# A change to a kernel

A Trainium2 kernel in Tile. Each change is traced through the code before it is run; then its result is given, and at the end why.

## The inputs

From the reference program:

~~~python
D_MODEL = 1024
BATCH = 1
SEQ = 256
DEPTH = 2
DEC_BATCH = 1
DEC_SEQ = 1024
PAST_LEN = 512
GRID_W = 64
MIX_W = D_MODEL
ATT_W = MIX_W // 2
SSM_W = MIX_W - ATT_W
N_HEADS = 4
D_V = ATT_W // N_HEADS
D_SUB = D_V // 2
ROPE_AXIS = D_SUB // 2
ROPE_THETA = 10000.0
Q_BLOCK = 128
SSM_CH = 16
SSM_GROUPS = SSM_W // SSM_CH
SSM_P = 64
D_FF = 2 * D_MODEL
CONV_W = 3
N_MOD = 6
EPS = 1e-6
kernel_name = 'hybrid_diffattn_s5_dit_step'
~~~

The reference program's inputs, by name, type and shape:

~~~text
x_prompt: float32 [1, 256, 1024]
x_sample: float32 [1, 1024, 1024]
cache_k: float32 [1, 2, 512, 4, 2, 64]
cache_v: float32 [1, 2, 512, 4, 128]
state_ssm: float32 [1, 2, 2, 32, 64, 2]
c: float32 [1, 1024]
c_ctx: float32 [1024]
w_mod: float32 [2, 1024, 6144]
b_mod: float32 [2, 6144]
g_norm1: float32 [2, 1024]
w_in: float32 [2, 1024, 2048]
q_norm: float32 [2, 64]
k_norm: float32 [2, 64]
lambda_q1: float32 [2, 64]
lambda_k1: float32 [2, 64]
lambda_q2: float32 [2, 64]
lambda_k2: float32 [2, 64]
subln_g: float32 [2, 128]
ssm_lambda_re: float32 [2, 2, 32, 64]
ssm_lambda_im: float32 [2, 2, 32, 64]
ssm_log_step: float32 [2, 2, 32]
ssm_b_re: float32 [2, 2, 32, 64, 16]
ssm_b_im: float32 [2, 2, 32, 64, 16]
ssm_c_re: float32 [2, 2, 32, 16, 64]
ssm_c_im: float32 [2, 2, 32, 16, 64]
ssm_d: float32 [2, 512]
w_glu: float32 [2, 512, 512]
b_glu: float32 [2, 512]
w_out: float32 [2, 1024, 1024]
g_norm2: float32 [2, 1024]
w_up: float32 [2, 1024, 4096]
conv_w: float32 [2, 3, 4096]
conv_b: float32 [2, 4096]
w_down: float32 [2, 2048, 1024]
~~~

## The kernel

This version passes the check below. Parts that the changes do not touch are left out, as marked.

~~~python
import contextlib
import itertools
import math
from contextlib import ExitStack
import concourse.bass as bass
import concourse.tile as tile
from concourse import mybir
from concourse._compat import with_exitstack
from concourse.masks import make_identity
F32 = mybir.dt.float32
F32R = mybir.dt.float32r
I32 = mybir.dt.int32
AF = mybir.ActivationFunctionType
ALU = mybir.AluOpType
AX = mybir.AxisListType
PSUM = bass.MemoryType.PSUM
DRAM = bass.MemoryType.DRAM
P = 128
D = 1024
KT = 8
NL = 1024
NC = 256
N = NL + NC
CH = ((0, 512, 0), (512, 512, 0), (1024, 256, 1))
GR = ((1, 2), (0,))
GC = ((512, N), (0, 512))
DEPTH = 2
H = 4
FF = 2048
EPS = 1e-6
# ... lines 31 to 37 stand in the diff
        dst = TAPS[name]
        nc.sync.dma_start(dst, ap.bitcast(F32) if ap.dtype == F32R else ap)
def dram(ap, off, pat):
    return bass.AP(tensor=ap.tensor, offset=ap.offset + off, ap=pat)
def f32(ap):
    return ap.bitcast(F32)
class with_bufs:
    def __init__(self, pool, **bufs):
        self.pool, self.bufs = pool, bufs
    def tile(self, shape, dt, tag, name, bufs=None):
        return self.pool.tile(shape, dt, tag=tag, bufs=bufs or self.bufs[tag], name=name)
class Carve:
    def __init__(self, get, size):
        self.get, self.size, self.cur, self.used, self.tags = get, size, None, 0, {}
    def tile(self, shape, dt, tag, bufs, name):
        n = math.prod(shape[1:])
        if tag not in self.tags:
            if self.cur is None or self.used + n > self.size:
                self.cur, self.used = self.get(), 0
            self.tags[tag] = self.cur[:, self.used:self.used + n]
            self.used += n
        ap = self.tags[tag] if dt == F32 else self.tags[tag].bitcast(dt)
        dims = "abcd"[:len(shape) - 1]
        if len(dims) == 1:
            return ap
        return ap.rearrange(f"p ({' '.join(dims)}) -> p {' '.join(dims)}", **dict(zip(dims, shape[1:])))
class Kern:
    def __init__(self, ctx, tc, a):
        self.tc, self.nc, self.a = tc, tc.nc, a
        self.ctx = ctx
        pool = lambda name, bufs, **kw: ctx.enter_context(tc.tile_pool(name=name, bufs=bufs, **kw))
        self.cst = pool("cst", 1)
        self.dp = pool("dp", 1, space=DRAM)
        self.psp, self.ptags, self.alias = None, {}, {}
        self.wp = pool("wp", 8)
        self.ap_ = pool("ap", 16)
        self.nm = 0
    def name(self, s):
        self.nm += 1
        return f"{s}_{self.nm}"
    def psum(self, alias=None, **tags):
        st = ExitStack()
        old = self.psp, self.ptags, self.alias
        self.psp = st.enter_context(self.tc.tile_pool(name=self.name("ps"), bufs=1, space=PSUM, reuse_waits="tile"))
        self.ptags, self.alias = tags, alias or {}
        def restore():
            self.psp, self.ptags, self.alias = old
        st.callback(restore)
        return st
    def bank(self, s="b"):
        tag = self.alias.get(s, s if s in self.ptags else "b")
        return self.psp.tile([P, 512], F32, tag=tag, bufs=self.ptags[tag], name=self.name(s))
    def A(self, s, dt=F32, pool=None, tag="A", cols=N):
        return (pool or self.ap_).tile([P, cols], dt, tag=tag, name=self.name(s))
    def raw(self, s="raw"):
        return self.wp.tile([P, 1024], F32, tag="raw", bufs=3, name=self.name(s))
    def split(self, src, eng_hi="act", eng_lo="pool", n=1024):
        nc = self.nc
        hi = self.wp.tile([P, 1024], F32R, tag="w", name=self.name("wh"))
        lo = self.wp.tile([P, 1024], F32R, tag="w", name=self.name("wl"))
        if eng_hi == "act":
            nc.scalar.copy(hi[:, :n], src[:, :n])
        else:
            nc.vector.tensor_copy(hi[:, :n], src[:, :n])
        if eng_lo == "pool":
            nc.gpsimd.tensor_tensor(lo[:, :n], src[:, :n], f32(hi)[:, :n], op=ALU.subtract)
        else:
            nc.vector.tensor_tensor(lo[:, :n], src[:, :n], f32(hi)[:, :n], op=ALU.subtract)
        return hi, lo
# ... lines 107 to 120 left out
    def sincos(self, pool, sn, cs, ang, n, tag):
# ... lines 122 to 128 left out
        v.tensor_scalar(k, k, MAGIC, None, op0=ALU.subtract)
# ... lines 130 to 137 left out
        v.scalar_tensor_tensor(sn, sn, 1.0, r, op0=ALU.add, op1=ALU.mult)
        v.tensor_scalar(cs, z, -1.0 / 3628800, None, op0=ALU.mult)
        for c in (1.0 / 40320, -1.0 / 720, 1.0 / 24, -0.5):
            v.scalar_tensor_tensor(cs, cs, c, z, op0=ALU.add, op1=ALU.mult)
        v.tensor_scalar(cs, cs, 1.0, None, op0=ALU.add)
        for _ in range(2):
# ... lines 144 to 162 stand in the diff
        make_identity(nc, self.ident)
        self.ones = cst.tile([P, 1], F32, name="ones")
        nc.vector.memset(self.ones, 1.0)
        self.zero = cst.tile([P, 1], F32, name="zero")
        nc.vector.memset(self.zero, 0.0)
        self.mhalf = cst.tile([P, 1], F32, name="mhalf")
        nc.vector.memset(self.mhalf, -0.5)
    def setup(self):
        nc, a, cst = self.nc, self.a, self.cst
        t = self.A("vab")
# ... lines 173 to 178 left out
        for nm, r0, n in (("g_norm1", 0, 8), ("g_norm2", 8, 8), ("b_mod", 16, 48), ("b_glu", 64, 4), ("conv_b", 68, 32)):
            nc.sync.dma_start(va[r0:r0 + n], row(a[nm]))
        nc.sync.dma_start(vb[0:96], a["conv_w"].rearrange("l w (r c) -> (w r) l c", c=P))
        nc.sync.dma_start(vb[96:97], row(a["subln_g"]))
        pb = self.bank()
        for l in range(DEPTH):
            nc.tensor.transpose(pb[:, l * P:(l + 1) * P], va[:, l], self.ident)
            nc.tensor.transpose(pb[:, (2 + l) * P:(3 + l) * P], vb[:, l], self.ident)
        V = cst.tile([P, 4, P], F32, name="V")
        nc.vector.tensor_copy(V, pb.rearrange("p (a b) -> p a b", a=4))
        self.VA, self.VB = [V[:, 0], V[:, 1]], [V[:, 2], V[:, 3]]
        tiles = lambda nm, n: [cst.tile([P, n, 2], F32, name=f"{nm}{l}") for l in range(DEPTH)]
        self.mod, self.A1, self.A2 = tiles("mod", 48), tiles("A1_", 8), tiles("A2_", 8)
# ... lines 192 to 196 left out
    def lambdas(self):
        nc, a, cst = self.nc, self.a, self.cst
# ... lines 199 to 207 left out
        self.nlam = cst.tile([P, 2], F32, name="nlam")
        self.subg = cst.tile([P, 2], F32, name="subg")
# ... lines 210 to 214 left out
    def mods(self, l, rounds):
        nc = self.nc
        for r in rounds:
            pb = self.bank("mod")
# ... lines 219 to 248 left out
        ss, sq = self.cst.tile([P, 10], F32, name="ss"), self.A("sq")
        xs, xp = a["x_sample"], a["x_prompt"]
# ... lines 251 to 272 left out
            t = self.wp.tile([P, 1024], F32, tag="raw", bufs=3, name=self.name("yn"))
# ... lines 274 to 287 left out
    def norm(self, pool, x, gr, A, B, hh, hl, tags=("T",), r=None):
        nc, v = self.nc, self.nc.vector
        c0, c1 = GC[gr]
# ... lines 291 to 304 left out
        rb = []
# ... lines 306 to 325 left out
    def column_sums(self, sq):
        ms, n = self.bank("ms"), sq.shape[1] // P
        for i in range(n):
            self.nc.tensor.matmul(ms[:, i:i + 1], sq[:, i * P:(i + 1) * P], self.ones, start=True, stop=True)
        return ms[:, 0:n]
# ... lines 331 to 334 left out
    def mm(self, wh, wl, wcol, kts, rh, rl, banks, gr=None, first=True, last=True):
        nc = self.nc
        for gr in (0, 1) if gr is None else (gr,):
            for n, (wk, k) in enumerate(kts):
                for p, (w, r) in enumerate(((wh, rh), (wh, rl), (wl, rh))):
                    for j in GR[gr]:
                        c0, cw, _ = CH[j]
                        nc.tensor.matmul(banks[j][:, 0:cw], w[:, wcol(wk):wcol(wk) + P], r[k][:, c0:c0 + cw],
                                         start=first and n == 0 and p == 0, stop=last and n == len(kts) - 1 and p == 2)
# ... lines 344 to 351 left out
        for _ in norm:
# ... lines 353 to 358 left out
    def wtile(self, w, col, kts=KT, row=0):
        t = self.raw()
        self.last_w = self.nc.sync.dma_start(t.rearrange("p (k c) -> p k c", k=kts),
                               w[row:row + kts * P, col:col + 1024 // kts].rearrange("(k p) c -> p k c", p=P))
        return t
# ... lines 364 to 456 left out
    def s5_setup(self, dst, tmp):
# ... lines 458 to 465 left out
        pb = self.bank("s5t")
        idm = self.ident[0:M, 0:M]
        st = ld[0:M, 256:512].rearrange("r (p e) -> r p e", e=2)
        for i, src in enumerate((ld[0:M, 0:128], ld[0:M, 128:256], st[:, :, 0], st[:, :, 1])):
# ... lines 470 to 473 left out
        for l, S in enumerate(dst):
# ... lines 475 to 530 left out
        for l, S in enumerate(dst):
# ... lines 532 to 553 left out
            Y, X = S["Y"], S["X"]
# ... lines 555 to 571 left out
        S, tiles = {}, []
# ... lines 573 to 583 left out
    def s5(self, pool, l, S, u_d, y_d, kt_d, new_ssm):
# ... lines 585 to 590 left out
        LE, LW, Bb, X, Y, mu, h0, h0s = (S[k] for k in ("LE", "LW", "Bb", "X", "Y", "mu", "h0", "h0s"))
# ... lines 592 to 684 left out
        def states(pr, E, WT, TP, U, tb, dec):
            Z, Q = t("Z", (2, 2, 160), 1), t("Q", (2, 2, 160), 1)
# ... lines 687 to 721 left out
            nc.scalar.copy(Hs[:, :, 1, 32], h0s[:, 1, gp])
            return Hs
        def outputs(pr, Hs, E, WT, TP, U, tb, dec):
            py = self.bank("y")
            for j in range(2):
                o = slice(j * 160, (j + 1) * 160)
# ... lines 728 to 731 left out
            nc.scalar.copy(ys, py[:, 0:320].rearrange("p (j c) -> p j c", j=2))
            for j in range(2):
                o = (2 * pr + j) * 16 * N
                nc.sync.dma_start(dram(y_d, o, [[128, 8], [N, 16], [1, 128]]), ys[:, j, 0:128])
                nc.sync.dma_start(dram(y_d, o + NL, [[32, 8], [N, 16], [1, 32]]), ys[:, j, 128:160])
        p = kernels(0, *prep(0))
        yield
        for pr in range(16):
            Hs = states(pr, *p)
            yield
            nxt = prep(pr + 1) if pr < 15 else None
            yield
            outputs(pr, Hs, *p)
            yield
            if nxt:
# ... lines 747 to 753 stand in the diff
            zm = self.A("z")
            nc.sync.dma_start(zm[:, 0:NL].rearrange("p (t c) -> p t c", t=8), dram(y_d, m * P * N + 896, [[N, P], [-128, 8], [1, 128]]))
            nc.sync.dma_start(zm[:, NL:N].rearrange("p (t c) -> p t c", t=8), dram(y_d, m * P * N + NL + 224, [[N, P], [-32, 8], [1, 32]]))
            nc.scalar.activation(zm, zm, AF.Gelu_apprx_tanh)
            h, lo = self.A("zh", F32R), self.A("zl", F32R)
            v.tensor_copy(h, zm)
            v.tensor_tensor(lo, zm, f32(h), op=ALU.subtract)
            z.append(zm)
            zh.append(h)
            zl.append(lo)
            yield
# ... lines 765 to 830 stand in the diff
                 "v": lambda h: a["cache_v"][0, l, :, h].rearrange("(i p) d -> p i d", p=P)}
        def load(src, n):
            t = pool.tile([P, 512], F32, tag="nat", bufs=3, name=self.name("nat"))
            nc.sync.dma_start(t[:, 0:n * P].rearrange("p (i c) -> p i c", c=P), src)
            return t
        def tr(t, n):
# ... lines 837 to 859 stand in the diff
            g.tensor_tensor(r2[0:64, o], x[64:128], f32(r2)[64:128, o], op=ALU.subtract)
        class Head:
# ... lines 862 to 868 stand in the diff
            s.VX = pool.tile([P, 512], F32, tag="vx", bufs=2, name=self.name("vx"))
            qt = lambda n: self.wp.tile([P, 1024], F32R, tag="w", name=self.name(n))
# ... lines 871 to 1012 stand in the diff
        nc, v = self.nc, self.nc.vector
        w = [self.VB[l][:, i * 32 + m:i * 32 + m + 1] for i in range(3)]
        for j, (c0, cw, s) in enumerate(CH):
            nc.scalar.activation(z[:, c0:c0 + cw], b[j][:, 0:cw], AF.Identity, bias=self.VA[l][:, 68 + m:69 + m], scale=w[1])
        def add(o0, n, bk, i0, wt):
            v.scalar_tensor_tensor(z[:, o0:o0 + n], b[bk][:, i0:i0 + n], wt, z[:, o0:o0 + n], op0=ALU.mult, op1=ALU.add)
# ... lines 1019 to 1030 left out
    def ffn(self, pool, l, x, hh, hl, norm, after):
        nc, v = self.nc, self.nc.vector
        def make(m):
            return self.split(self.wtile(self.a["w_up"][l], m * P)) + ({},)
        def use(m, st, gr):
            wh, wl, b = st
            b.update(self.banks("up", gr))
# ... lines 1038 to 1060 left out
        PR = dict(pool=pool, tag="PR")
        first = []
        ms = (16, 0, 17)
        self.staggered(3, lambda i: make(ms[i]), lambda i, st, gr: use(ms[i], st, gr) or (gr and first.append(st)), norm)
        prev = None
        for g in range(8):
# ... lines 1067 to 1076 left out
            if g < 7:
                prev = cur
        W = [[wdown(g, dq) for dq in range(2)] for g in (6, 7)]
        for gr in range(2):
# ... lines 1081 to 1093 left out
def tile_backbone(ctx: ExitStack, tc: tile.TileContext, a: dict, outs: list):
    nc = tc.nc
    y_prompt, y_sample, new_k, new_v, new_ssm = outs
    K = Kern(ctx, tc, a)
    SQ = [K.dp.tile([N, 512], F32, name=f"{s}_d{l}") for l in range(DEPTH) for s in "qkv"]
    region = lambda nm, **kw: tc.tile_pool(name=nm, bufs=1, reuse_waits="tile", **kw)
    x_d = [K.dp.tile([KT, P, N], F32, name=f"x_d{l}") for l in range(DEPTH)]
# ... lines 1101 to 1103 left out
    R = r3.enter_context(region("r3"))
    X = lambda: [R.tile([P, N], F32, tag="X", bufs=8, name=K.name("x")) for _ in range(KT)]
    x = X()
    RT = with_bufs(R, T=3, PR=4)
    ps = K.psum(b=8)
    K.constants()
    K.setup()
    ss = K.load_x(x)
    get = lambda pool: lambda n, nm: pool.tile([P, n], F32, tag=nm, bufs=1, name=K.name(nm))
    S0, _ = K.s5_views(get(R1P))
    S1, tiles1 = K.s5_views(lambda n, nm: K.A(nm))
    setup = K.s5_setup((S0, S1), Carve(lambda: K.A("s5w"), N))
    next(setup)
    for _ in K.mods(0, [0]):
        pass
    r = K.rms(ss, 10)
    next(setup, None)
    s5_d = K.dp.tile([P, sum(n for _, n in tiles1)], F32, name="s5_d")
# ... lines 1122 to 1125 left out
    K.lambdas()
    n1 = lambda gr, l, r=None: K.norm(RT, x, gr, K.A1[l], K.mod[l][:, 0:8, :], hh, hl, r=r)
    hh, hl = [], []
    for _ in n1(0, 0, r[:, 4:10]):
        pass
    for l in range(DEPTH):
# ... lines 1132 to 1138 stand in the diff
            for d in range(KT):
                nc.sync.dma_start(x_d[l][d], x[d])
        r3.close()
        if l:
            r1p = ExitStack()
            R1P = r1p.enter_context(region(f"r1p_{l}"))
            S0, tiles = K.s5_views(get(R1P))
            o = 0
            for t, n in tiles:
                nc.gpsimd.dma_start(t[:, 0:n], s5_d[:, o:o + n])
                o += n
        K.tabp = r1p.enter_context(region(f"r1q_{l}"))
        tables = K.rope_tables(K.tabp, l, "k", nc.gpsimd)
        ps.close()
        with region(f"r1_{l}") as R1, K.psum(b=3, si=2, y=1, kt=1, mod=1, alias=dict(ct="kt", wt="kt")):
            if True:
                weave(K.qkv(R1, l, hh, hl, tables, q_d, k_d, v_d, new_k, new_v), 30,
                      (K.s5(R1, l, S0, u_d, y_d, kt_d, new_ssm), 65, 26),
# ... lines 1157 to 1164 stand in the diff
        R = r3.enter_context(region(f"r3_{l}"))
        RT = with_bufs(R, T=3, PR=4)
        for _ in range(4):
            K.A("pr", pool=RT, tag="PR")
        X = lambda: [R.tile([P, N], F32, tag="X", bufs=8, name=K.name("x")) for _ in range(KT)]
# ... lines 1170 to 1187 stand in the diff
        hh, hl = [], []
        after = n1(0, l + 1) if l + 1 < DEPTH else K.store_x(x, y_prompt, y_sample, 0)
        K.ffn(RT, l, x, h2, l2, g1, after)
        for _ in after:
            pass
    for _ in K.store_x(x, y_prompt, y_sample, 1):
        pass
    ps.close()
    r3.close()
def weave(main, n, *others):
    done = [0] * len(others)
    for i in range(n):
        for j, (g, steps, over) in enumerate(others):
            while done[j] < min(steps, -(-(i + 1) * steps // over)):
                next(g, None)
                done[j] += 1
        next(main, None)
    for g in (main,) + tuple(o[0] for o in others):
        for _ in g:
            pass
def rope_constants():
    import numpy as np
    n = np.arange(NL)
    inv = (1.0 / (np.float32(10000.0) ** (np.arange(16, dtype=np.float32) / np.float32(16)))).astype(np.float32)
    out = np.zeros((NL, 2, 2, 2, 16), np.float32)
# ... lines 1213 to 1235 left out
~~~

## The check

Each version is built for the chip and then run in the instruction-level simulator with its race detector on. The run must end, and the outputs must be finite and agree with the reference within bounds. A version can fail by a data race, a semaphore race, a deadlock, NaN or inf, wrong values, a read of memory that it has not written, or a refusal by the build. The simulator fills memory that was never written with NaN and refuses most reads of bytes that still belong to an earlier tile. Tile gives a tile its slot at its first write; tiles of one tag take their slots in the order in which the code first writes them, while other ready work may be reordered; a deadlock over slots is found when the kernel is built.

## Change 1, to the kernel above

~~~diff
--- before.py
+++ after.py
@@ -31,7 +31,12 @@
 MAGIC = 12582912.0
 TAPS = None
 E0B = 5
-ATT_ORDER = (0, 1, 2, 3, 8, 9, 4, 5, 6, 7)
+FPOS = True
+LAG = 1
+BGS = ((0, 1, 4, 5, 8, 9, 12, 13), (0, 4, 8, 12), (0, 4, 8, 12), (0, 3, 4, 7, 8, 10, 11, 12, 14, 1), ())
+LATE, CUT = True, 4
+PLAN = ({2: "c", 3: "c", 4: "c", 5: "c", 6: "p", 7: "p", 10: "p", 11: "p", 14: "p", 15: "p"},) + 2 * ({2: "p", 3: "p", 4: "c", 5: "c", 6: "c", 7: "pfc", 9: "f", 10: "p", 11: "p", 13: "f", 14: "p", 15: "f"},) + ({4: "c", 5: "c", 6: "c", 7: "fc", 9: "f", 13: "f", 15: "f"}, {0: "f", 1: "f"})
+CTX_AT, FIN_AT, RA, AVN, AVK, PIPE = 2, 2, 3, (1,1,1), 0, False
 TCKW = dict(schedule_with_timeline_sim=True)
 def tap(nc, name, ap):
     if TAPS is not None and name in TAPS:
@@ -144,19 +149,32 @@
             v.tensor_tensor(z, sn, sn, op=ALU.mult)
             v.scalar_tensor_tensor(sn, sn, 2.0, cs, op0=ALU.mult, op1=ALU.mult)
             v.tensor_scalar(cs, z, -2.0, 1.0, op0=ALU.mult, op1=ALU.add)
-    def rsqrt(self, pool, v, n, tag, eng="pool"):
+    def rsqrt(self, pool, v, n, tag, eng="dve"):
+        y = pool.tile([P, 10], F32, tag=f"{tag}y", bufs=2, name=self.name(tag))[:, 0:n]
+        for _ in self.rsqrt_steps(pool, y, v, n, tag, eng):
+            pass
+        return y
+    def rsqrt_steps(self, pool, y, v, n, tag, eng="dve"):
         nc = self.nc
-        t = lambda s: pool.tile([P, 10], F32, tag=f"{tag}{s}", bufs=2, name=self.name(tag))[:, 0:n]
-        y, w = t("y"), t("w")
-        if eng == "pool":
-            nc.gpsimd.tensor_tensor(y, v, self.mhalf[:, 0:1].to_broadcast([P, n]), op=ALU.pow)
+        w = pool.tile([P, 10], F32, tag=f"{tag}w", bufs=2, name=self.name(tag))[:, 0:n]
+        steps = 1
+        if eng == "dve":
+            i = pool.tile([P, 10], I32, tag=f"{tag}i", bufs=2, name=self.name(tag))[:, 0:n]
+            nc.vector.tensor_scalar(i, v.bitcast(I32), 1, None, op0=ALU.logical_shift_right)
+            yield
+            nc.vector.tensor_scalar(y.bitcast(I32), i, -1.0, 1597463007.0, op0=ALU.mult, op1=ALU.add)
+            yield
+            steps = 3
         else:
             nc.scalar.activation(w, v, AF.Sqrt)
             nc.vector.reciprocal(y, w)
-        nc.vector.tensor_tensor(w, y, y, op=ALU.mult)
-        nc.vector.scalar_tensor_tensor(w, w, -0.5, v, op0=ALU.mult, op1=ALU.mult)
-        nc.vector.scalar_tensor_tensor(y, w, 1.5, y, op0=ALU.add, op1=ALU.mult)
-        return y
+        for _ in range(steps):
+            nc.vector.tensor_tensor(w, y, y, op=ALU.mult)
+            yield
+            nc.vector.scalar_tensor_tensor(w, w, -0.5, v, op0=ALU.mult, op1=ALU.mult)
+            yield
+            nc.vector.scalar_tensor_tensor(y, w, 1.5, y, op0=ALU.add, op1=ALU.mult)
+            yield
     def constants(self):
         nc, cst = self.nc, self.cst
         self.ident = cst.tile([P, P], F32, name="ident")
@@ -747,7 +765,7 @@
                 p = kernels(pr + 1, *nxt)
             yield
         nc.sync.dma_start(dram(new_ssm, l * 8192, [[2, 128], [256, 32], [1, 2]]), FS)
-    def glu(self, pool, l, y_d, o_d):
+    def glu(self, pool, l, y_d, o_d, out):
         nc, v = self.nc, self.nc.vector
         z, zh, zl = [], [], []
         for m in range(4):
@@ -765,66 +783,75 @@
         for m2 in range(2):
             wh, wl = self.split(self.wtile(self.a["w_glu"][l], m2 * 256, kts=4))
             for m in (2 * m2, 2 * m2 + 1):
-                big = self.psp.tile([P, 1024], F32, tag="S2", bufs=2, name=self.name("glu"))
-                b = [big[:, 0:512], big[:, 512:1024], self.bank("glu")]
+                b = [self.bank("glu") for _ in CH]
                 self.mm(wh, wl, lambda k: k * 256 + (m % 2) * P, [(k, k) for k in range(4)], zh, zl, b)
                 for j, (c0, cw, s) in enumerate(CH):
                     sg = pool.tile([P, 512], F32, tag="at", bufs=3, name=self.name("sg"))
                     nc.scalar.activation(sg[:, 0:cw], b[j][:, 0:cw], AF.Sigmoid, bias=self.VA[l][:, 64 + m:65 + m])
                     v.tensor_tensor(z[m][:, c0:c0 + cw], sg[:, 0:cw], z[m][:, c0:c0 + cw], op=ALU.mult)
-                nc.sync.dma_start(o_d[m], z[m])
-                yield
-    def exps(self, pool, banks, e0):
+                nc.sync.dma_start(o_d[:, m // 2, m % 2], z[m][:, 0:512])
+                yield
+        S = [self.A("o", F32R) for _ in range(5)]
+        for m in range(4):
+            h1, l1, h2, l2 = S[m][:, 0:512], S[m][:, 512:1024], S[m][:, 1024:1280], S[4][:, m * 256:(m + 1) * 256]
+            for h, lo, c in ((h1, l1, slice(512, 1024)), (h2, l2, slice(1024, N))):
+                nc.scalar.copy(h, z[m][:, c])
+                v.tensor_tensor(lo, z[m][:, c], f32(h), op=ALU.subtract)
+            out.append({1: (h1, l1), 2: (h2, l2)})
+            yield
+    def w_ssm(self, l, x_d, o_d, og, spare):
         nc, v = self.nc, self.nc.vector
-        s = lambda tag, n: pool.tile([P, n], F32, tag=tag, bufs=4, name=self.name(tag))
-        e1 = pool.tile([P, 1536], F32, tag="e1", bufs=2, name=self.name("e1"))
-        rs = s("rs", 2)
-        for i, (bs, e) in enumerate(zip(banks, (e0, e1))):
-            two = len(bs) > 1
-            bs = list(enumerate(bs))[::-1]
-            mx, ac = s("mx", 3), s("ac", 2) if two else rs[:, i:i + 1]
-            for j, (b, c0, w) in bs:
-                v.tensor_reduce(mx[:, j:j + 1], b, axis=AX.X, op=ALU.max, negate=True)
-            if two:
-                v.tensor_tensor(mx[:, 2:3], mx[:, 0:1], mx[:, 1:2], op=ALU.min)
-            for j, (b, c0, w) in bs:
-                nc.scalar.activation(e[:, c0:c0 + w], b, AF.Exp, bias=mx[:, 2:3] if two else mx[:, 0:1], accum_out=ac[:, j:j + 1])
-            if two:
-                v.tensor_tensor(rs[:, i:i + 1], ac[:, 0:1], ac[:, 1:2], op=ALU.add)
-        return e1, rs
-    def combine(self, pool, l, e0, e1, rs, nk, r0):
-        nc, v = self.nc, self.nc.vector
-        cf = pool.tile([P, 2], F32, tag="cf", bufs=4, name=self.name("cf"))
-        v.reciprocal(cf[:, 0:1], rs[:, 1:2])
-        v.scalar_tensor_tensor(cf[:, 1:2], rs[:, 0:1], self.nlam[:, l:l + 1], cf[:, 0:1], op0=ALU.mult, op1=ALU.mult)
-        for c0 in range(0, nk, 512):
-            c = slice(c0, min(c0 + 512, nk))
-            v.scalar_tensor_tensor(e0[:, c], e1[:, c], cf[:, 1:2], e0[:, c], op0=ALU.mult, op1=ALU.add)
-        nc.gpsimd.tensor_copy(r0, rs[:, 0:1])
-    def av(self, pool, es, vs, out):
-        nc = self.nc
-        po = self.bank("av")
-        nkt = len(vs)
-        def turn(kp):
-            pb = self.bank("aT")
-            for k2 in range(2):
-                for qi in range(2):
-                    k = 2 * kp + k2
-                    o = k2 * 256 + qi * P
-                    nc.tensor.transpose(pb[:, o:o + P], es[qi][:, k * P:(k + 1) * P], self.ident)
-            at = pool.tile([P, 512], F32, tag="at", bufs=3, name=self.name("at"))
-            nc.scalar.copy(at, pb)
-            return at
-        nxt = turn(0)
-        for kp in range(nkt // 2):
-            at, nxt = nxt, turn(kp + 1) if kp + 1 < nkt // 2 else None
-            for k2 in range(2):
-                k = 2 * kp + k2
-                nc.tensor.matmul(po[:, 0:256], vs[k], at[:, k2 * 256:(k2 + 1) * 256], start=k == 0, stop=k == nkt - 1)
-            if kp == nkt // 4 - 1:
-                yield
-        nc.scalar.copy(out, po[:, 0:256])
-    def attention(self, pool, l, q_d, k_d, v_d, oh, ol, glu):
+        ds = [(gr, d) for gr in range(2) for d in range(KT)]
+        def load_w(d):
+            nc.sync.dma_start(w.rearrange("p (k c) -> p k c", k=4),
+                              self.a["w_out"][l, 512:D, d * P:(d + 1) * P].rearrange("(k p) c -> p k c", p=P))
+        def load_x(gr, d):
+            nc.sync.dma_start(x[:, 0:GC[gr][1] - GC[gr][0]], x_d[d][:, GC[gr][0]:GC[gr][1]])
+        def split():
+            v.tensor_copy(hl[:, 0:512], w)
+            v.tensor_tensor(hl[:, 512:1024], w, f32(hl)[:, 0:512], op=ALU.subtract)
+        hl, t1, t2 = (self.raw(n) for n in ("wo", "ws", "xs"))
+        hl = hl.bitcast(F32R)
+        w, x, spare[:] = t1[:, 0:512], t2[:, 0:768], (t1[:, 512:1024], t2[:, 768:1024])
+        load_w(0)
+        yield
+        split()
+        for n, (gr, d) in enumerate(ds):
+            if n + 1 < len(ds):
+                load_w(ds[n + 1][1])
+            load_x(gr, d)
+            if gr and not d:
+                og, ts = [], []
+                yield
+                for _ in range(2):
+                    ts.append(self.wp.tile([P, 1024], F32, tag="w", name=self.name("os")))
+                    nc.sync.dma_start(ts[-1].rearrange("p (m c) -> p m c", m=2), o_d[:, len(ts) - 1])
+                yield
+                for t in ts:
+                    yield
+                    for m in range(2):
+                        S, src = self.A("o", F32R), t[:, m * 512:(m + 1) * 512]
+                        nc.scalar.copy(S[:, 0:512], src)
+                        nc.gpsimd.tensor_tensor(S[:, 512:1024], src, f32(S)[:, 0:512], op=ALU.subtract)
+                        og.append({0: (S[:, 0:512], S[:, 512:1024])})
+                    yield
+            for j in GR[gr]:
+                yield
+                o, cw, s = CH[j]
+                b = self.bank("bg")
+                for k in range(4):
+                    h, lo = og[k][j]
+                    for p, (a, r) in enumerate(((0, h), (0, lo), (512, h))):
+                        nc.tensor.matmul(b[:, 0:cw], hl[:, a + k * P:a + (k + 1) * P], r, start=k == 0 and p == 0, stop=k == 3 and p == 2)
+                yield
+                xs = x[:, o - GC[gr][0]:o - GC[gr][0] + cw]
+                v.scalar_tensor_tensor(xs, b[:, 0:cw], self.mod[l][:, 16 + d, s:s + 1], xs, op0=ALU.mult, op1=ALU.add)
+                if j == GR[gr][-1]:
+                    self.last_x = nc.sync.dma_start(x_d[d][:, GC[gr][0]:GC[gr][1]], x[:, 0:GC[gr][1] - GC[gr][0]])
+                    if n + 1 < len(ds):
+                        split()
+        yield
+    def attention(self, pool, l, q_d, k_d, v_d, oh, ol, glu, bg, spare, rest):
         nc, a, v, g = self.nc, self.a, self.nc.vector, self.nc.gpsimd
         rows = lambda src, h, i0, n: src[i0 * P:(i0 + n) * P, h * P:(h + 1) * P].rearrange("(i p) c -> p i c", p=P)
         cache = {"k": lambda h: a["cache_k"][0, l, :, h].rearrange("(i p) s d -> p i (s d)", p=P),
@@ -837,23 +864,25 @@
             pb = self.bank("qkT")
             for i in range(n):
                 nc.tensor.transpose(pb[:, i * P:(i + 1) * P], t[:, i * P:(i + 1) * P], self.ident)
+            return pb, n
+        def sb(pb, n):
             x = pool.tile([P, 512], F32, tag="natT", bufs=2, name=self.name("natT"))
             nc.scalar.copy(x[:, 0:n * P], pb[:, 0:n * P])
             return x
-        def put_k(x, K, c0):
+        def put_k(x, K, c0, g=g, cp=g.tensor_copy):
             a0, a1 = K
             o = slice(c0, c0 + x.shape[1])
-            g.tensor_copy(a0[0:64, o], x[0:64])
-            g.tensor_copy(a1[64:128, o], x[64:128])
+            cp(a0[0:64, o], x[0:64])
+            cp(a1[64:128, o], x[64:128])
             g.tensor_tensor(a0[64:128, o], x[0:64], f32(a0)[0:64, o], op=ALU.subtract)
             g.tensor_tensor(a1[0:64, o], x[64:128], f32(a1)[64:128, o], op=ALU.subtract)
-        def put_q(x, Q, c0):
+        def put_q(x, Q, c0, g=g, cp=g.tensor_copy):
             o = slice(c0, c0 + x.shape[1])
             (q1, q2), (r1, r2) = Q
-            g.tensor_copy(q1[0:64, o], x[0:64])
-            g.tensor_copy(q2[64:128, o], x[0:64])
-            g.tensor_copy(r1[0:64, o], x[64:128])
-            g.tensor_copy(r2[64:128, o], x[64:128])
+            cp(q1[0:64, o], x[0:64])
+            cp(q2[64:128, o], x[0:64])
+            cp(r1[0:64, o], x[64:128])
+            cp(r2[64:128, o], x[64:128])
             g.tensor_tensor(q1[64:128, o], x[0:64], f32(q1)[0:64, o], op=ALU.subtract)
             g.tensor_tensor(q2[0:64, o], x[0:64], f32(q1)[0:64, o], op=ALU.subtract)
             g.tensor_tensor(r1[64:128, o], x[64:128], f32(r2)[64:128, o], op=ALU.subtract)
@@ -862,7 +891,9 @@
             pass
         def prep(h):
             s = Head()
+            put = lambda f, *a: f(*a, cp=v.tensor_copy) if h == 0 else f(*a)
             s.r0s = pool.tile([P, 10], F32, tag="r0s", bufs=2, name=self.name("r0s"))
+            s.ms = self.cst.tile([P, 10], F32, tag="oms", bufs=2, name=self.name("oms"))
             s.K = [self.A("k0", F32R), self.A("k1", F32R)]
             s.KX = [pool.tile([P, 512], F32R, tag="kx", bufs=4, name=self.name("kx")) for _ in range(2)]
             s.V = self.A("v")
@@ -871,142 +902,291 @@
             qc = lambda n: pool.tile([P, 256], F32R, tag="qc", bufs=4, name=self.name(n))
             s.Q = [(qt("q1"), qt("q2")), (qt("r1"), qt("r2"))]
             s.QC = [(qc("q1"), qc("q2")), (qc("r1"), qc("r2"))]
-            s.orw = None
+            s.orw = s.oh = None
             bk = lambda t, n: [t[:, k * P:(k + 1) * P] for k in range(n)]
-            s.lat = [[(s.K, 0, 512)], [(s.K, 512, 512)], [(s.K, 1024, 256), (s.KX, 0, 256)]], bk(s.V, 10) + bk(s.VX, 2), 1536
-            s.ctx = [[(s.KX, 256, 256)]], bk(s.VX, 4)[2:], 256
+            s.keys = [(s.K, 0, 512)], [(s.K, 512, 512)], [(s.K, 1024, 256), (s.KX, 0, 256)]
+            s.vl, s.vc = bk(s.V, 10) + bk(s.VX, 2), bk(s.VX, 4)[2:]
             tc_, tq = load(cache["k"](h), 4), load(rows(q_d, h, 0, 4), 4)
             yield s
-            put_k(tr(tc_, 4), s.K, 0)
-            yield
+            pb = tr(tc_, 4)
+            yield
+            put(put_k, sb(*pb), s.K, 0)
             tk = load(rows(k_d, h, 0, 4), 4)
-            put_q(tr(tq, 4), s.Q, 0)
+            yield
+            pb = tr(tq, 4)
+            yield
+            put(put_q, sb(*pb), s.Q, 0)
+            t2 = load(rows(k_d, h, 4, 4), 4)
             blk = lambda t, i, n: t[:, i * P:(i + n) * P].rearrange("p (i c) -> p i c", c=P)
             nc.sync.dma_start(blk(s.V, 0, 4), cache["v"](h))
             nc.sync.dma_start(blk(s.V, 4, 6), rows(v_d, h, 0, 6))
             nc.sync.dma_start(blk(s.VX, 0, 4), rows(v_d, h, 6, 4))
             yield
-            t2 = load(rows(k_d, h, 4, 4), 4)
-            put_k(tr(tk, 4), s.K, 512)
-            yield
+            pb = tr(tk, 4)
+            yield
+            put(put_k, sb(*pb), s.K, 512)
             t3 = load(rows(q_d, h, 4, 4), 4)
-            x = tr(t2, 4)
-            put_k(x[:, 0:256], s.K, 1024)
-            put_k(x[:, 256:512], s.KX, 0)
-            yield
+            yield
+            pb = tr(t2, 4)
+            yield
+            x = sb(*pb)
+            put(put_k, x[:, 0:256], s.K, 1024)
+            put(put_k, x[:, 256:512], s.KX, 0)
             t4 = load(rows(k_d, h, 8, 2), 2)
-            t5 = load(rows(q_d, h, 8, 2), 2)
-            put_k(tr(t4, 2)[:, 0:256], s.KX, 256)
-            yield
-            put_q(tr(t3, 4), s.Q, 512)
-            yield
-            put_q(tr(t5, 2)[:, 0:256], s.QC, 0)
-            yield
-        def scores(s, i):
-            keys = (s.lat if i < 8 else s.ctx)[0]
-            sl = slice((i % 8) * P, (i % 8) * P + P)
-            banks = []
-            for sub, q in enumerate(s.Q if i < 8 else s.QC):
-                S2 = self.psp.tile([P, 1024], F32, tag="S2", bufs=2, name=self.name("S2"))
-                S1 = self.bank("S1") if len(keys) > 2 else None
+            nc.sync.dma_start(t4[:, 256:512].rearrange("p (i c) -> p i c", c=P), rows(q_d, h, 8, 2))
+            yield
+            pb = tr(t3, 4)
+            yield
+            put(put_q, sb(*pb), s.Q, 512)
+            yield
+            pb = tr(t4, 4)
+            yield
+            x = sb(*pb)
+            put(put_k, x[:, 0:256], s.KX, 256)
+            put(put_q, x[:, 256:512], s.QC, 0)
+            yield
+        def scores(t, sub):
+            sl, q = slice(t.i * P, (t.i + 1) * P), t.s.Q[sub]
+            out = []
+            for j, pieces in enumerate(t.s.keys):
+                b = self.bank("S")
                 for p in range(2):
-                    for j, pieces in reversed(list(enumerate(keys))):
-                        b, o = (S2, j * 512) if j < 2 else (S1, 0)
-                        for n, (kk, c0, w) in enumerate(pieces):
-                            nc.tensor.matmul(b[:, o:o + w], q[p][:, sl], kk[sub][:, c0:c0 + w], start=p == 0 and n == 0,
-                                             stop=p == 1 and n == len(pieces) - 1)
-                            o += w
-                banks.append([(S2, 0, 1024), (S1, 1024, 512)] if S1 is not None else [(S2[:, 0:256], 0, 256)])
-            return banks
-        def finish(s):
-            orw, sq = s.orw, self.A("osq")
-            nc.scalar.activation(sq, orw, AF.Square)
-            ex = pool.tile([P, 10], F32, tag="ex", bufs=2, name=self.name("ex"))
-            v.scalar_tensor_tensor(ex, s.r0s, EPS, s.r0s, op0=ALU.mult, op1=ALU.mult)
-            ms = self.column_sums(sq)
-            m = pool.tile([P, 10], F32, tag="msv", bufs=2, name=self.name("msv"))
-            v.scalar_tensor_tensor(m, ms, 1.0 / P, ex, op0=ALU.mult, op1=ALU.add)
-            r = self.rsqrt(self.cst, m, 10, "ra")
-            yield
-            for j, (c0, cw, _) in enumerate(CH):
+                    o = 0
+                    for n, (kk, c0, w) in enumerate(pieces):
+                        nc.tensor.matmul(b[:, o:o + w], q[p][:, sl], kk[sub][:, c0:c0 + w], start=p == 0 and n == 0,
+                                         stop=p == 1 and n == len(pieces) - 1)
+                        o += w
+                out.append((b, j * 512, 512))
+            return out
+        small = lambda tag, n: pool.tile([P, n], F32, tag=tag, bufs=6, name=self.name(tag))
+        class Tile:
+            def __init__(t, h, i):
+                t.i, t.s = (i + 4) % 8 if h == H - 1 else i, heads[h]
+                t.e = [pool.tile([P, 1536], F32, tag=f"e{j}", bufs=b, name=self.name(f"e{j}")) for j, b in ((0, E0B), (1, 2))]
+                t.rs = t.s.r0s[:, t.i:t.i + 1], small("rs", 1)
+                t.ac = [None, None]
+        def maxima(bs):
+            mx = small("mx", 4)
+            for j, (b, c0, w) in enumerate(bs):
+                v.tensor_reduce(mx[:, j:j + 1], b, axis=AX.X, op=ALU.max, negate=True)
+                yield
+            if len(bs) == 1:
+                return mx[:, 0:1]
+            v.tensor_reduce(mx[:, 3:4], mx[:, 0:len(bs)], axis=AX.X, op=ALU.min)
+            return mx[:, 3:4]
+        def exps(t, sub, bs, mx):
+            many = len(bs) > 1
+            t.ac[sub] = small("ac", 3) if many else t.rs[sub]
+            for j, (b, c0, w) in enumerate(bs):
+                nc.scalar.activation(t.e[sub][:, c0:c0 + w], b, AF.Exp, bias=mx, accum_out=t.ac[sub][:, j:j + 1])
+                yield
+        def total(t, sub):
+            if t.ac[sub] is not t.rs[sub]:
+                v.tensor_reduce(t.rs[sub], t.ac[sub], axis=AX.X, op=ALU.add)
+        def combine(e0, e1, rs, t=None, out=None):
+            if t:
+                total(t, 1)
+                yield
+            cf = pool.tile([P, 2], F32, tag="cf", bufs=4, name=self.name("cf"))
+            v.reciprocal(cf[:, 0:1], rs[1])
+            yield
+            if PIPE:
+                yield
+            v.scalar_tensor_tensor(cf[:, 1:2], rs[0], self.nlam[:, l:l + 1], cf[:, 0:1], op0=ALU.mult, op1=ALU.mult)
+            yield
+            n = e0.shape[1]
+            for c0 in range(0, n, 512):
+                c = slice(c0, min(c0 + 512, n))
+                v.scalar_tensor_tensor((e0 if out is None else out)[:, c], e1[:, c], cf[:, 1:2], e0[:, c], op0=ALU.mult, op1=ALU.add)
+                yield
+        def av(s, es, vs, o):
+            nkt = len(vs)
+            def turn(kp):
+                pb = self.bank("aT")
+                for k2 in range(2):
+                    for qi in range(2):
+                        k = 2 * kp + k2
+                        c = k2 * 256 + qi * P
+                        nc.tensor.transpose(pb[:, c:c + P], es[qi][:, k * P:(k + 1) * P], self.ident)
+                at = pool.tile([P, 512], F32, tag="at", bufs=3, name=self.name("at"))
+                nc.scalar.copy(at, pb)
+                return at
+            nxt = turn(0)
+            yield
+            po = self.bank("av")
+            for kp in range(nkt // 2):
+                at, nxt = nxt, turn(kp + 1) if kp + 1 < nkt // 2 else None
+                for k2 in range(2):
+                    k = 2 * kp + k2
+                    nc.tensor.matmul(po[:, 0:256], vs[k], at[:, k2 * 256:(k2 + 1) * 256], start=k == 0, stop=k == nkt - 1)
+                if nxt is None:
+                    if s.orw is None:
+                        s.orw = self.A("orw")
+                    nc.scalar.copy(s.orw[:, o:o + 256], po[:, 0:256])
+                    sq = pool.tile([P, 256], F32, tag="osq", bufs=1, name=self.name("osq"))
+                    nc.scalar.activation(sq, po[:, 0:256], AF.Square)
+                yield nxt is None
+            ex = pool.tile([P, 2], F32, tag="ex", bufs=2, name=self.name("ex"))
+            r0 = s.r0s[:, o // P:o // P + 2]
+            v.scalar_tensor_tensor(ex, r0, EPS, r0, op0=ALU.mult, op1=ALU.mult)
+            for i in range(2):
+                nc.tensor.matmul(po[:, 256 + i:257 + i], sq[:, i * P:(i + 1) * P], self.ones, start=True, stop=True)
+            v.scalar_tensor_tensor(s.ms[:, o // P:o // P + 2], po[:, 256:258], 1.0 / P, ex, op0=ALU.mult, op1=ALU.add)
+        def context(s):
+            es, e = (spare[1], spare[0][:, 0:256]), spare[0]
+            for i in (8, 9):
+                sl = slice((i - 8) * P, (i - 7) * P)
+                b = self.bank("ctx")
+                for sub, q in enumerate(s.QC):
+                    for p in range(2):
+                        nc.tensor.matmul(b[:, sub * 256:(sub + 1) * 256], q[p][:, sl], s.KX[sub][:, 256:512], start=p == 0, stop=p == 1)
+                yield
+                mx, rs = small("mx", 4), (s.r0s[:, i:i + 1], small("rs", 1))
+                v.tensor_reduce(mx[:, 0:2], b.rearrange("p (s k) -> p s k", s=2), axis=AX.X, op=ALU.max, negate=True)
+                for sub in range(2):
+                    c = slice(sub * 256, (sub + 1) * 256)
+                    nc.scalar.activation(e[:, c], b[:, c], AF.Exp, bias=mx[:, sub:sub + 1], accum_out=rs[sub])
+                yield
+                yield
+                for _ in combine(e[:, 0:256], e[:, 256:512], rs, out=es[i - 8]):
+                    pass
+                yield
+            avs.append(av(s, es, s.vc, NL))
+        def finish(s, chunks):
+            i0, i1 = min(CH[j][0] for j in chunks) // P, max(CH[j][0] + CH[j][1] for j in chunks) // P
+            r = self.cst.tile([P, 10], F32, tag="ray", bufs=2, name=self.name("ra"))
+            steps = self.rsqrt_steps(self.cst, r[:, i0:i1], s.ms[:, i0:i1], i1 - i0, "ra")
+            trickle.append(steps)
+            yield
+            yield
+            while trickle:
+                drip()
+            for j in chunks:
+                c0, cw, _ = CH[j]
                 b = self.bank("rb")
                 for i in range(c0 // P, (c0 + cw) // P):
                     nc.tensor.transpose(b[:, i * P - c0:(i + 1) * P - c0], r[:, i:i + 1].to_broadcast([P, P]), self.ident)
-                v.scalar_tensor_tensor(orw[:, c0:c0 + cw], orw[:, c0:c0 + cw], self.subg[:, l:l + 1], b[:, 0:cw],
-                                       op0=ALU.mult, op1=ALU.mult)
-                yield
-            h, lo = self.A("oah", F32R), self.A("oal", F32R)
-            nc.scalar.copy(h, orw)
-            g.tensor_tensor(lo, orw, f32(h), op=ALU.subtract)
-            oh.append(h)
-            ol.append(lo)
-            yield
-        order = ATT_ORDER
-        tiles = [(h, i) for h in range(H) for i in order]
-        heads = {}
+                yield
+                c = slice(c0, c0 + cw)
+                v.scalar_tensor_tensor(s.orw[:, c], s.orw[:, c], self.subg[:, l:l + 1], b[:, 0:cw], op0=ALU.mult, op1=ALU.mult)
+                if j != chunks[-1]:
+                    yield
+            if s.oh is None:
+                s.oh, s.ol = self.A("oah", F32R), self.A("oal", F32R)
+                oh.append(s.oh)
+                ol.append(s.ol)
+            c = slice(i0 * P, i1 * P)
+            nc.scalar.copy(s.oh[:, c], s.orw[:, c])
+            g.tensor_tensor(s.ol[:, c], s.orw[:, c], f32(s.oh)[:, c], op=ALU.subtract)
+            yield
+        heads, avs, late, trickle = {}, [], [], []
         def start(h):
             g = prep(h)
             heads[h] = next(g)
             return g
-        first = start(0)
+        def both(g):
+            for _ in g:
+                if next(g, 0) == 0:
+                    return
+                yield
+        first = both(start(0))
         for _ in itertools.zip_longest(glu, first):
             pass
-        nk = lambda s, i: (s.lat if i < 8 else s.ctx)[2]
-        def expo(n):
-            h, i = tiles[n]
-            e0 = pool.tile([P, 1536], F32, tag="e0", bufs=E0B, name=self.name("e0"))
-            return (e0,) + self.exps(pool, banks.pop(n), e0)
-        banks = {0: scores(heads[0], order[0])}
-        cur = None
-        es, nxt, fin, avs = [], None, None, None
-        for n in range(len(tiles) + 1):
-            if n < len(tiles):
-                h, i = tiles[n]
-                if i == order[1] and h + 1 < H:
-                    nxt = start(h + 1)
-                if n + 1 < len(tiles):
-                    h2, i2 = tiles[n + 1]
-                    banks[n + 1] = scores(heads[h2], i2)
-                new = expo(n)
-            if avs is not None:
-                next(avs, None)
-            if cur is not None:
-                hp, ip = tiles[n - 1]
-                s = heads[hp]
-                self.combine(pool, l, *cur, nk(s, ip), s.r0s[:, ip:ip + 1])
-                es.append(cur[0])
-                for gen in (nxt, fin):
-                    if gen is not None:
-                        next(gen, None)
-                if len(es) == 2:
-                    if avs is not None:
-                        for _ in avs:
-                            pass
-                    if s.orw is None:
-                        s.orw = self.A("orw")
-                    avs = self.av(pool, es, (s.lat if ip < 8 else s.ctx)[1], s.orw[:, (ip // 2) * 256:(ip // 2 + 1) * 256])
-                    es = []
-                if ip == order[1] and hp > 0:
-                    fin = finish(heads[hp - 1])
-            cur = new
-            yield
-        for _ in avs:
-            pass
-        for _ in finish(heads[H - 1]):
-            pass
+        def turn_av(n=1):
+            for _ in range(n):
+                if late and late[0][1] >= LAG:
+                    next(late.pop()[0], None)
+                if late:
+                    late[0][1] += 1
+                if avs and next(avs[0], 0) == 1:
+                    late.append([avs.pop(0), 0])
+        step = lambda g: next(g or iter(()), None)
+        def drip():
+            if trickle and next(trickle[0], 0) == 0:
+                trickle.pop()
+        order = self.tc.manual_schedule(engines={mybir.EngineType.PE, mybir.EngineType.DVE, mybir.EngineType.Activation})
+        with order:
+            tiles = [(h, i) for h in range(H) for i in range(8)]
+            nxt = fin = ctx = None
+            step(bg)
+            step(bg)
+            done, pair = None, []
+            t = None
+            for n, (h, i) in enumerate(tiles + [(H, 0)]):
+                prev, t = t, Tile(h, i) if h < H else None
+                if i == 1:
+                    nxt = start(h + 1) if h + 1 < H else None
+                if i == 0:
+                    ctx = context(heads[h]) if h < H else None
+                if i == 3 and 0 < h < H:
+                    fin = finish(heads[h - 1], (0, 1, 2))
+                if h == H:
+                    step(fin)
+                    fin = finish(heads[H - 1], (1, 2))
+                for sub in range(2):
+                    if t:
+                        bs = scores(t, sub)
+                    plan = PLAN[h].get(2 * i + sub, "")
+                    gens = [{"p": nxt, "c": ctx, "f": fin}[x] for x in plan]
+                    if 2 * i + sub in BGS[h]:
+                        gens.append(bg)
+                    after = [gen for gen in gens if (LATE if gen is bg else FPOS)]
+                    for gen in gens:
+                        if gen not in after:
+                            step(gen)
+                    turn_av(AVN[0])
+                    for gen in after:
+                        step(gen)
+                    if sub == 0:
+                        small_ops = combine(*prev.e, prev.rs, prev) if prev else iter(())
+                    if t:
+                        m = maxima(bs)
+                        while True:
+                            try:
+                                next(m)
+                            except StopIteration as x:
+                                mx = x.value
+                                break
+                            drip()
+                        for k, _ in enumerate(exps(t, sub, bs, mx)):
+                            if k == AVK:
+                                turn_av(AVN[1 + sub])
+                        if len(bs) <= AVK:
+                            turn_av(AVN[1 + sub])
+                    for _ in itertools.islice(small_ops, CUT) if sub == 0 else small_ops:
+                        drip()
+                    if sub == 0 and prev:
+                        pair.append(prev.e[0])
+                        if len(pair) == 2:
+                            avs.append(av(prev.s, pair, prev.s.vl, (prev.i // 2) * 256))
+                            pair = []
+                    elif sub and t:
+                        total(t, 0)
+                    for gen in gens:
+                        step(gen)
+            for gen in (fin, bg):
+                for _ in gen:
+                    pass
+            while avs or late:
+                turn_av()
+        rest.append(finish(heads[H - 1], (0,)))
+        yield
     def accumulate(self, l, x, banks, gt, d):
         for j, b in banks.items():
             c0, cw, s = CH[j]
             self.nc.vector.scalar_tensor_tensor(x[d][:, c0:c0 + cw], b[:, 0:cw], self.mod[l][:, gt + d, s:s + 1],
                                                 x[d][:, c0:c0 + cw], op0=ALU.mult, op1=ALU.add)
-    def w_out(self, l, x, oh, ol, norm):
+    def w_out(self, l, x, oh, ol, norm, rest):
         for gr in range(2):
             for d in range(KT):
-                wh, wl = self.split(self.wtile(self.a["w_out"][l], d * P))
+                if d % 2 == 0:
+                    with self.tc.issue_after(self.last_x.ins):
+                        w = self.wtile(self.a["w_out"][l], d * P, kts=4)
+                    wh, wl = self.split(w)
                 b = self.banks("wo", gr)
-                order = [(k, k) for k in (0, 1, 2, 4, 5, 6, 7, 3)]
-                self.mm(wh, wl, lambda k: k * P, order, oh, ol, b, gr)
+                self.mm(wh, wl, lambda k: k * 256 + d % 2 * P, [(k, k) for k in range(4)], oh, ol, b, gr)
                 self.accumulate(l, x, b, 16, d)
+                next(iter(()) if gr else rest, None)
                 if gr and d in (1, 3, 5):
                     next(norm)
     def conv(self, l, z, b, m):
@@ -1132,7 +1312,7 @@
         u_d = K.dp.tile([512, N], F32, name=f"u_d{l}")
         y_d = K.dp.tile([512, N], F32, name=f"y_d{l}")
         kt_d = K.dp.tile([32, 16, 240], F32, name=f"kt_d{l}")
-        o_d = K.dp.tile([4, P, N], F32, name=f"o_d{l}")
+        o_d = K.dp.tile([P, 2, 2, 512], F32, name=f"o_d{l}")
         q_d, k_d, v_d = SQ[3 * l:3 * l + 3]
         K.u_proj(RT, l, hh, hl, u_d, n1(1, l, None if l else r[:, 0:4]))
         with tc.issue_after(K.last_w.ins) if l == 0 else contextlib.nullcontext():
@@ -1157,8 +1337,9 @@
                       (itertools.chain(K.mods(0, [1, 2]), K.mods(1, [0, 1, 2])) if l == 0 else iter(()), 40, 30))
         r1p.close()
         oh, ol = [], []
-        with region(f"r2_{l}") as R2, K.psum(aT=3, av=1, alias=dict(qkT="aT", ms="aT", rb="aT", S1="aT", glu="aT")):
-            for _ in K.attention(R2, l, q_d, k_d, v_d, oh, ol, K.glu(R2, l, y_d, o_d)):
+        with region(f"r2_{l}") as R2, K.psum(S=5, aT=2, av=1, alias=dict(qkT="aT", ms="aT", rb="aT", glu="S", ctx="aT", bg="aT")):
+            og, spare, rest = [], [], []
+            for _ in K.attention(R2, l, q_d, k_d, v_d, oh, ol, K.glu(R2, l, y_d, o_d, og), K.w_ssm(l, x_d[l], o_d, og, spare), spare, rest):
                 pass
         ps = K.psum(b=8)
         r3 = ExitStack()
@@ -1170,18 +1351,10 @@
         x = X()
         for d in range(KT):
             nc.sync.dma_start(x[d], x_d[l][d])
-        for m in range(4):
-            h_, l_ = K.A("osh", F32R), K.A("osl", F32R)
-            o = K.A("os", pool=RT, tag="T")
-            nc.sync.dma_start(o, o_d[m])
-            nc.scalar.copy(h_, o)
-            nc.vector.tensor_tensor(l_, o, f32(h_), op=ALU.subtract)
-            oh.append(h_)
-            ol.append(l_)
         hh, hl = [], []
         n2 = lambda gr: K.norm(RT, x, gr, K.A2[l], K.mod[l][:, 24:32, :], hh, hl, ("PR", "PR", "PR", "PR", "T", "T"))
         g0 = n2(0)
-        K.w_out(l, x, oh, ol, g0)
+        K.w_out(l, x, oh, ol, g0, rest[0])
         for _ in g0:
             pass
         g1, h2, l2 = n2(1), hh, hl
~~~

### Trace

1. Hunks in order.
- Constants: `PLAN`, `BGS`, `CUT=4`, `AVN=(1,1,1)`, `AVK=0`, `LAG=1`.
- `rsqrt`: default engine "dve", integer seed, three Newton steps, as a generator; tags `ray`, `raw`, `rai` in `cst`.
- `glu`: three banks of tag `S`; only columns 0:512 go to `o_d`; the rest is split into five `A` tiles.
- New `w_ssm`: three `raw` tiles, two `w` tiles, four `A` tiles, bank `bg` (alias `aT`), read-modify-write of `x_d`.
- `tr`/`sb`, `put_k`, `put_q`: transposition and evacuation separated; head 0 copies on VectorE.
- `prep`: `s.ms` (`oms`, bufs 2); `t4` holds keys and queries.
- `scores`…`finish` and the main loop: rewritten under `manual_schedule`; `context` uses `spare`.
- `w_out`: four k-tiles, `rest` interleaved.
- `o_d` is `[P,2,2,512]`; PSUM `S=5, aT=2, av=1`; the `osh/osl` block is removed.

2. `rsqrt_steps`. The shift has I32 in and out. `-1.0*i + 1597463007.0` runs in fp32; near 1.6e9 the spacing is 128, a relative seed error about 1e-5. The seed's 3.4 % error falls to about 2e-3, 5e-6, then rounding. `w` and `i` are written before they are read. Accuracy holds.

3. Space. PSUM is 5+2+1 = 8 banks. Region r2 per partition: `at` 6144, `nat` 6144, `natT` 4096, `kx` 8192, `vx` 4096, `qc` 4096, `e0` 30720, `e1` 12288, `osq` 1024 new, total 76800 plus small tags. `ap` 16×5120 = 81920, `wp` 8×4096+3×4096 = 45056. Sum 203776, about 9 KiB under 208 KiB; `cst` is partly left out. Growth is about 1 KiB.

4. Steps of `bg`. The generator has 1 + 8×4 (group 0) + 9 (n=8: yields for load, load, two per `ts`, then 2... counted: 1+1+4+2 = 8) + 7×2 + 1 = 56 yields with the corrected 8. Each `BGS` slot steps twice: head 0 gives 16, head 1 gives 8, head 2 gives 8, head 3 has distinct values {0,1,3,4,7,8,10,11,12,14}, 20. With 2 up front: 18 after head 0, 26 after head 1, 34 after head 2, 54 after head 3; the drain does the rest. `spare` is filled at step 1, before `context` first runs (slot 2).

5. Are the `A` slots (16) exceeded? In `glu`: z, zh, zl 12, head 0 K0, K1, V 3 = 15; zh and zl are free before S0..S4 are written. S lives until step 33 (head 2, slot 12). Head 2: S 5; oh/ol of heads 0 and 1 4; K, V of head 2 3, of head 3 3; orw 1 and orw 2. Timing: orw 2 is first written when the first pair's `av` ends. That `av` is queued at slot 4, advances two steps a slot, seventh step at slot 7. Head 3's K0/K1 are written at slot 2 (second "p" step), V at slot 3. At slot 7: S 5, oh0/ol0 2, six K/V, orw 1, orw 2 = 15. `finish(1)` steps: slot 7 two, slot 9 two (chunk 0), slot 13 two (chunk 1), slot 15 two, which writes oh1/ol1. By then S is free: 2+6+2+2 = 12. The four `og` tiles arrive at steps 37 and 39 in head 3: oh 4, K/V 3, orw 2, orw 3, four `o` = 13, then oh2/ol2 15. It fits.

6. `w` tag (8): Q of two heads fills it. The `os` loads are step 35, head 3 slot 0, after head 2's last scores; Q3 4 + 2 = 6.

7. Does `aT` (2 slots) deadlock in fixed order? In a slot the "after" step takes a bank, the end step evacuates it. `turn` evacuates its bank at once. With one generator holding a bank, `turn` has the other slot. Slots with several holders: head 0 slot 4 "c"+bg: context steps 5 and 6 (steps 1-4 in slots 2, 3 cover i=8, so steps 5, 6 write `ctx` for i=9 and read it). Step 5 takes a `ctx` bank, bg takes a `bg` bank or only evacuates. Parity: steps 1 to first yield; 2 up to the yield at the top of j; step 3 matmul, 4 evacuation. Odd steps take the bank, so in slot 4 both banks are held. Between them `exps` with `k == AVK` calls `turn_av(AVN[1])`. At slot 4, sub 0, `avs.append` comes after that call, but `context` queues its `av` only on step 9. Context yields four times per i, so steps 1-8 span slots 2-5; is step 9 ever made? Head 0's plan has "c" at 2,3,4,5 only, eight steps. Step 8 runs `combine` for i=9 and stops at the final `yield`.

8. So for head 0 `avs.append(av(s, es, s.vc, NL))` needs a ninth step. Heads 1-2: "c" at 4,5,6,7: eight steps. Head 3: 4,5,6,7: eight steps. Recount of yields per i: after the matmuls 1; after the exps `yield`, `yield` 2; after `combine` 1; total 4, eight in all. The eighth `next` returns at the eighth yield, before the append. `ctx` is then replaced at the next `i == 0`, and the drain covers only `(fin, bg)`. Does `FPOS` add steps? `gens` are stepped once in `after` and once at the end: two a slot. The context `av` is never queued.

9. Consequence. Before `finish`, `s.ms[:, 8:10]` and `s.orw[:, 1024:1280]` are written only by that `av` (`o = NL`, `o // P = 8`). `finish(heads[0], (0,1,2))` has i0 = 0, i1 = 1280//128 = 10. Its first step, head 1 slot 7, appends `steps`; the next `drip()` issues `tensor_scalar(i, v.bitcast(I32), 1, ...)` on `s.ms[:, 0:10]`. Columns 8:10 of this first `oms` tile were never written. `oms` is a new tag in the long-lived `cst` pool, so no earlier tile owned those bytes; they hold NaN fill. The integer shift and seed give a finite number, but `w*(-0.5)*v` multiplies by NaN, so r[:, 8:10] is NaN. Then `s.orw[:, 1024:1280]` is read unwritten, in an `A` slot that earlier tiles (zh, zl and others) filled across all N columns: bytes of an earlier tile, which the simulator refuses.

10. Remaining holders of `aT`. Heads 1-2 slot 4 "c"+bg: both banks held, `avs` may still hold the previous head's last pair (queued slot 0, steps at slots 1-4: seventh at slot 4's first call). No `turn` in between. Slot 7 "pfc": prep takes a bank; context steps 7-8 take none; finish steps 1-2 none. Head 3 slot 4 likewise; slot 7 one holder. Slots with "p" avoid `BGS` in heads 0-2. No cycle appears.

11. `w_ssm` against `w_out`: `x_d` gets the SSM half, then `w_out` adds rows 0:512 with `k*256 + d%2*P`, matching `kts=4`. Group 0 needs columns 512:N of oh3, written by `finish(3,(1,2))`; head 3's tile order starts at 4. `rest` finishes chunk 0 in four steps before group 1.

12. Weighing. The context `av` is never issued on any schedule. The first symptom is a read of never-written `s.ms` columns, followed by a stale read of `orw`; both are reads of unwritten memory, with NaN on the way as the alternative label. The forecast is a failure by such a read.

Verdict before the run: it reads memory that it has not written, or goes out of bounds (chance of passing: 6 in 100).

### Result

The version read memory that it had not written, or went out of bounds.

~~~text
RuntimeError: Attempt to read data for sbuf tensor oms_1056_5095 (id: 853) accessed memory that's partially uninitialized
~~~

## Trying a fix

Step 8 of the trace, with step 9, found this: the refused tile `oms_1056_5095` bears the `oms` tag of `s.ms`, partially uninitialized because columns 8:10 never come. The eighth step of `context` must queue its `av`, so only the first pass keeps its closing `yield`.

~~~diff
--- before.py
+++ after.py
@@ -1051,5 +1051,6 @@
                 for _ in combine(e[:, 0:256], e[:, 256:512], rs, out=es[i - 8]):
                     pass
-                yield
+                if i == 8:
+                    yield
             avs.append(av(s, es, s.vc, NL))
         def finish(s, chunks):
~~~

Step eight now queues the context `av` behind the head's first pair, in slot 5 or 7. It takes two turns, at slots 8 and 9; each pair uses seven of eight turns, so the delay is gone by slot 0 of the next head, well before `finish`. At slot 8 only `bg` holds an `aT` bank, leaving one for `turn`. `e0` peaks at four of five. The unseen later code remains the main risk. Chance of passing: 77 in 100.

The patched version passed the check.

The pass confirms the cause; the slot counts above follow from the printed code, and a pass does not show them. The patched version was not run on a chip. The patch cures the fault: the eighth step now queues the missing `av`. It gives up only one closing `yield`, with no wait and no part of the change. The printed plans show no other generator that stops short of work: `prep` gets its twelve steps, and `finish` writes its outputs before its last yield.

## Why change 1 failed

A generator runs no further than the yield that its last `next` reaches, so work behind that yield is lost unless a drain follows; this comes from the code. Before the change, query tiles 8 and 9 stood in `ATT_ORDER` and passed through the main loop, which queued their `av` and ended with `for _ in avs`. A chip would be harmed too (not run): the context attention output in `s.orw[:, 1024:1280]` is never computed.

The trace in hindsight. The forecast was right, by the real cause, found in steps 8 and 9. Step 4's total of 56 yields stands: 1+32+8+14+1, with six plus two for n=8; only its first "9" was wrong, and it corrected that. Step 5 is false at "seventh step at slot 7": that `av` is queued after slot 4's two `turn_av` calls, so it takes steps 1 to 6 in slots 5 to 7 and its seventh in slot 8; the count of 15 tiles is unchanged. Step 9 erred where it let the NaN of those columns flow on into `r[:, 8:10]`; the message shows the read itself refused. The second symptom, the unwritten `s.orw[:, 1024:1280]`, has the same cause and goes with the repair, as the pass of the patched version bears out. Step 3 rested on left-out `cst` lines; the build succeeded, which settles space and slot deadlock.

To carry over. When a generator is advanced by a fixed plan and never drained, count its yields against the steps it receives and check that code after the last yield is reached; then list the columns that only this code writes.
